# A change to a kernel

A Trainium2 kernel in Tile for eight cores. Each change is traced through the code before it is run; then its result is given, and at the end why.

## The inputs

From the reference program:

~~~python
D_MODEL = 1024
BATCH = 1
SEQ = 256
DEPTH = 1
HEAD_DIM = 64
N_HEADS_SB = 8
N_HEADS_MOBA = 8
D_SB = N_HEADS_SB * HEAD_DIM
D_MOBA = N_HEADS_MOBA * HEAD_DIM
SB_Q_BLOCK = 128
MOBA_BLOCK = 256
MOBA_TOPK = 3
MOBA_Q_CHUNK = 16
REL_BUCKETS = 32
REL_MAX_DIST = 128
N_EXPERTS = 32
TOP_K = 4
D_EXPERT = D_MODEL
SWIGLU_LIMIT = 7.0
SWIGLU_ALPHA = 1.702
RMS_EPS = 1e-6
IN_SPLIT_POINTS = (D_SB, 2 * D_SB, 3 * D_SB, 3 * D_SB + D_MOBA, 3 * D_SB + 2 * D_MOBA, 3 * D_SB + 3 * D_MOBA, 3 * D_SB + 3 * D_MOBA + D_MODEL)
D_IN_PROJ = 3 * D_SB + 3 * D_MOBA + 2 * D_MODEL
kernel_name = "hybrid_stickbreak_moba_moe_block"
_gather_blocks = jax.vmap(jax.vmap(lambda blk, idx: blk[idx]))
_drawn_inputs = setup_float32
def setup_float32(seed: int = 0) -> dict:
    key = jax.random.key(0)
    ks = jax.random.split(key, 15)
    f32 = jnp.float32
    nrm = lambda k, shape, s: jax.random.normal(k, shape, f32) * s
    return {
        "x": nrm(ks[0], (BATCH, SEQ, D_MODEL), 1.0),
        "norm_mix_g": 1.0 + nrm(ks[1], (DEPTH, D_MODEL), 0.02),
        "w_in": nrm(ks[2], (DEPTH, D_MODEL, D_IN_PROJ), D_MODEL ** -0.5),
        "w_proj_sb": nrm(ks[3], (DEPTH, D_SB, D_MODEL), D_SB ** -0.5),
        "w_proj_moba": nrm(ks[4], (DEPTH, D_MOBA, D_MODEL), D_MOBA ** -0.5),
        "w_out": nrm(ks[5], (DEPTH, D_MODEL, D_MODEL), D_MODEL ** -0.5),
        "rel_bias": nrm(ks[6], (REL_BUCKETS, N_HEADS_MOBA), 0.5),
        "norm_ffn_g": 1.0 + nrm(ks[7], (DEPTH, D_MODEL), 0.02),
        "w_router": nrm(ks[8], (DEPTH, D_MODEL, N_EXPERTS), D_MODEL ** -0.5),
        "b_router": nrm(ks[9], (DEPTH, N_EXPERTS), 0.01),
        "w_gate_up": nrm(ks[10], (DEPTH, N_EXPERTS, D_MODEL, 2 * D_EXPERT), D_MODEL ** -0.5),
        "b_gate_up": nrm(ks[11], (DEPTH, N_EXPERTS, 2 * D_EXPERT), 0.02),
        "w_down": nrm(ks[12], (DEPTH, N_EXPERTS, D_EXPERT, D_MODEL), D_EXPERT ** -0.5),
        "b_down": nrm(ks[13], (DEPTH, N_EXPERTS, D_MODEL), 0.02),
        "norm_final_g": 1.0 + nrm(ks[14], (D_MODEL,), 0.02),
    }
def setup_float32(seed=0):
    import zlib
    import numpy as np
    out = dict(_drawn_inputs(seed))
    spreads = {}
    factors = {'b_gate_up': 5.383, 'b_down': 6.134, 'norm_final_g': 2.876}
    for name, (base, spread) in spreads.items():
        noise = np.random.default_rng([zlib.crc32(name.encode()), seed]).standard_normal(out[name].shape)
        drawn = base * np.exp(spread * noise) if base else spread * noise
        out[name] = __import__('jax').numpy.asarray(drawn.astype(out[name].dtype))
    for name, factor in factors.items():
        out[name] = (out[name] * factor).astype(out[name].dtype)
    return out
def setup_inputs():
    return {k: jnp.asarray(v).astype(jnp.bfloat16) for k, v in setup_float32(0).items()}
~~~

## The kernel

This version passes the check below.

~~~python
import math
import numpy as np
import ml_dtypes
import concourse.bass as bass
from concourse import mybir
from concourse.kernels.custom_comms.mesh import tile_mesh_einops_device
BF = mybir.dt.bfloat16
F32 = mybir.dt.float32
A = mybir.AluOpType
AF = mybir.ActivationFunctionType
AX = mybir.AxisListType
G8 = [list(range(8))]
C8 = ("core_a", "core_b", "hbm")
NEG = -1.0e30
NW = 32
CAP = 64
DEPTH = 3
HPT = BF
def input_shard_spec():
    return {
        "w_gate_up": (None, C8, None, None),
        "b_gate_up": (None, C8, None),
        "w_down": (None, C8, None, None),
        "b_down": (None, C8, None),
        "w_proj_sb": (None, None, C8),
        "w_proj_moba": (None, None, C8),
        "w_out": (None, C8, None),
        "rel_bias": (None, C8),
    }
def _buckets():
    n = np.arange(256)
    nf = np.maximum(n, 1).astype(np.float32)
    large = 16 + (np.log(nf / np.float32(16)) / np.float32(math.log(8)) * np.float32(16)).astype(np.int32)
    large = np.minimum(large, 31)
    return np.where(n < 16, n, large)
def _consts():
    i = np.arange(128)
    ident = np.eye(128, dtype=np.float32)
    ntri = -(i[:, None] >= i[None, :]).astype(np.float32)
    nones = -np.ones((128, 128), np.float32)
    zmask = np.where(i[:, None] >= i[None, :], np.float32(NEG), np.float32(0))
    tris = (i[:, None] < i[None, :]).astype(np.float32)
    ones = np.ones((128, 128), np.float32)
    iota = np.broadcast_to(np.arange(1, CAP + 1, dtype=np.float32)[None, :], (128, CAP))
    flip = np.ascontiguousarray(ident[::-1])
    cb = np.concatenate([ident, ntri, nones, zmask, tris, ones, flip, iota], axis=1).astype(ml_dtypes.bfloat16)
    oh = np.zeros((33, 384), np.float32)
    b = _buckets()
    for j in range(256):
        oh[b[255 - j], j] = 1.0
    oh[32, 256:] = NEG
    tok = (i % 64) // 2
    bo = (tok[:, None] == tok[None, :]).astype(np.float32) / 1024
    bt = (tok[:, None] == (i % 32)[None, :]).astype(np.float32) / 1024
    cf = np.concatenate([ident, bo, bt], axis=1).astype(np.float32)
    return cb, oh.astype(ml_dtypes.bfloat16), cf
def kernel(tc, ins, outs):
    nc = tc.nc
    out = outs[0]
    cb_np, oh_np, cf_np = _consts()
    cb_d = nc.inline_tensor(cb_np, name="cb_const")
    oh_d = nc.inline_tensor(oh_np, name="oh_const")
    cf_d = nc.inline_tensor(cf_np, name="cf_const")
    pid = nc.partition_id()
    w_in = ins["w_in"]
    x = ins["x"]
    with tc.sbuf_pool(name="wpool", bufs=NW) as wpool, tc.sbuf_pool(name="main", bufs=1) as sb:
        xs = sb.tile([128, 2, 1024], BF, name="xs", tag="A4")
        wi = sb.tile([128, 8, 640], BF, name="wi", tag="D10")
        cb = sb.tile([128, 128 * 7 + CAP], BF, name="cb")
        gm = sb.tile([128, 8], BF, name="gm")
        gf = sb.tile([128, 8], BF, name="gf")
        wv = w_in[0].rearrange("(k p) c -> p k c", p=128)
        def wi_load(eng, src, dst, n=64):
            eng.dma_start(out=wi[:, :, dst:dst + n], in_=wv[:, :, bass.ds(pid * n + src, n)])
        nc.sync.dma_start(out=xs[:, 0, :], in_=x[0, 0:128, :])
        nc.scalar.dma_start(out=cb[:], in_=cb_d[:, :])
        nc.sync.dma_start(out=xs[:, 1, :], in_=x[0, 128:256, :])
        nc.gpsimd.dma_start(out=gm[:], in_=ins["norm_mix_g"][0].rearrange("(k p) -> p k", p=128), allow_slow_non_contiguous=True)
        rb = sb.tile([33, 1], BF, name="rb")
        oh = sb.tile([33, 384], BF, name="oh")
        nc.vector.memset(rb[:], 1.0)
        wi_load(nc.sync, 0, 0)
        wi_load(nc.scalar, 1536, 64)
        wi_load(nc.sync, 512, 128)
        wi_load(nc.scalar, 2048, 192)
        nc.gpsimd.dma_start(out=rb[0:32, :], in_=ins["rel_bias"][:, :])
        nc.gpsimd.dma_start(out=oh[:], in_=oh_d[:, :])
        wi_load(nc.sync, 1024, 256)
        wi_load(nc.sync, 2560, 320)
        wi_load(nc.sync, 3072, 384, 128)
        wi_load(nc.sync, 4096, 512, 128)
        ident = cb[:, 0:128]
        ntri = cb[:, 128:256]
        nones = cb[:, 256:384]
        zmask = cb[:, 384:512]
        tris = cb[:, 512:640]
        ones = cb[:, 640:768]
        flip = cb[:, 768:896]
        iota = cb[:, 896:896 + CAP]
        wp = sb.tile([128, 8, 128], BF, name="wp")
        wo = sb.tile([128, 1024], BF, name="wo")
        wr = sb.tile([128, 8, 32], BF, name="wr")
        cf = sb.tile([128, 384], F32, name="cf")
        xo = sb.tile([128, 256], BF, name="xo")
        gfb = sb.tile([128, 256], BF, name="gfb")
        gnb = sb.tile([128, 256], BF, name="gnb")
        brb = sb.tile([32, 32], BF, name="brb")
        bgu = sb.tile([4, 2048], BF, name="bgu")
        bdn = sb.tile([4, 1024], BF, name="bdn")
        def late_loads():
            nc.sync.dma_start(out=wp[0:64], in_=ins["w_proj_sb"][0].rearrange("(r p) c -> p r c", p=64))
            nc.sync.dma_start(out=wp[64:128], in_=ins["w_proj_moba"][0].rearrange("(r p) c -> p r c", p=64))
            nc.sync.dma_start(out=wo[:], in_=ins["w_out"][0])
            nc.gpsimd.dma_start(out=cf[:], in_=cf_d[:, :])
            nc.gpsimd.dma_start(out=wr[:], in_=ins["w_router"][0].rearrange("(k p) e -> p k e", p=128))
            nc.gpsimd.dma_start(out=gf[:], in_=ins["norm_ffn_g"][0].rearrange("(k p) -> p k", p=128), allow_slow_non_contiguous=True)
            xg = x[0, bass.ds(pid * 32, 32)].rearrange("t (u j f) -> u t j f", u=2, j=2)
            for u in range(2):
                lo = u * 64
                nc.gpsimd.dma_start(out=xo[lo:lo + 64, :], in_=xg[u])
                gsrc = ins["norm_ffn_g"][0, u * 512:(u + 1) * 512].rearrange("(j f) -> j f", j=2)
                nc.gpsimd.dma_start(out=gfb[lo:lo + 64, :], in_=gsrc.unsqueeze(0).broadcast_to([32, 2, 256]))
                gsrc = ins["norm_final_g"][u * 512:(u + 1) * 512].rearrange("(j f) -> j f", j=2)
                nc.gpsimd.dma_start(out=gnb[lo:lo + 64, :], in_=gsrc.unsqueeze(0).broadcast_to([32, 2, 256]))
            nc.gpsimd.dma_start(out=brb[:], in_=ins["b_router"][0:1, :].broadcast_to([32, 32]))
            nc.gpsimd.dma_start(out=bgu[:], in_=ins["b_gate_up"][0])
            nc.gpsimd.dma_start(out=bdn[:], in_=ins["b_down"][0])
        wch = {}
        stream = []
        def wload(key, src, shape):
            t = wpool.tile(shape, BF, name="wt", tag="w")
            d = nc.sync.dma_start(out=t[:], in_=src)
            if len(stream) >= DEPTH:
                tc.add_manual_dep(d.ins, stream[-DEPTH].ins.name, mybir.DependencyInfo(mybir.DependencyClass.Sync, mybir.DependencyReason.DATA))
            stream.append(d)
            wch[key] = t
        def load_gu(e):
            gu = ins["w_gate_up"][0, e].rearrange("(k p) c -> p k c", p=128)
            for k in range(8):
                wload(("g", e, k), gu[:, k, :], [128, 2048])
        def load_dn(e):
            dn = ins["w_down"][0, e].rearrange("(k p) c -> p k c", p=128)
            for u in range(2):
                for f4 in range(2):
                    wload(("d", e, u, f4), dn[:, 4 * f4:4 * f4 + 4, u * 512:(u + 1) * 512], [128, 4, 512])
        late_loads()
        for e in ("g0", "g1", "d0", "g2", "d1"):
            (load_gu if e[0] == "g" else load_dn)(int(e[1]))
        tiny = sb.tile([1, 8], F32, name="tiny")
        nc.vector.memset(tiny[:], 0.0)
        nc.scalar.activation(tiny[:, 0:1], tiny[:, 1:2], AF.Softplus)
        onesf = sb.tile([128, 128], F32, name="onesf")
        nc.vector.memset(onesf[:], 1.0)
        mh = sb.tile([128, 2], F32, name="mh")
        nc.vector.memset(mh[:], -0.5)
        dram_t = nc.dram_tensor("toep_scratch", [1, 384], BF, kind="Internal")
        with tc.psum_pool(name="psA", bufs=8) as ps:
            def pst(n, dt=F32, p=128):
                return ps.tile([p, n], dt, name="pt", tag="ps")
            xnT = sb.tile([128, 8, 256], BF, name="xnT", tag="C4")
            sq = sb.tile([128, 1024], BF, name="sq", tag="sq")
            ss = sb.tile([128, 2], F32, name="ss")
            rx = sb.tile([128, 2], F32, name="rx")
            for a in range(2):
                nc.scalar.activation(sq[:], xs[:, a, :], AF.Square, accum_out=ss[:, a:a + 1])
            for a in range(2):
                for k4 in range(2):
                    tp = pst(512, BF)
                    for k in range(4):
                        nc.tensor.transpose(tp[:, k * 128:(k + 1) * 128], xs[:, a, (k4 * 4 + k) * 128:(k4 * 4 + k + 1) * 128], ident)
                    nc.vector.tensor_tensor(out=xnT[:, k4 * 4:k4 * 4 + 4, a * 128:(a + 1) * 128], in0=tp[:].rearrange("p (k t) -> p k t", k=4), in1=gm[:, k4 * 4:k4 * 4 + 4].unsqueeze(2).broadcast_to([128, 4, 128]), op=A.mult)
            nc.gpsimd.tensor_scalar(out=ss[:], in0=ss[:], scalar1=1.0 / 1024, scalar2=1e-6, op0=A.mult, op1=A.add)
            nc.gpsimd.tensor_tensor(out=rx[:], in0=ss[:], in1=mh[:], op=A.pow)
            dg = sb.tile([128, 256], F32, name="dg")
            for a in range(2):
                nc.vector.tensor_scalar(out=dg[:, a * 128:(a + 1) * 128], in0=ident, scalar1=rx[:, a:a + 1], scalar2=None, op0=A.mult)
            q_ps, k_ps = pst(256), pst(256)
            v_ps = pst(256)
            for k in range(8):
                nc.tensor.matmul(q_ps[:], lhsT=wi[:, k, 0:128], rhs=xnT[:, k, :], start=k == 0, stop=k == 7)
            rb_ps = pst(256)
            nc.tensor.matmul(rb_ps[:], lhsT=onesf[:], rhs=dg[:], start=True, stop=True)
            rB = sb.tile([128, 256], F32, name="rB")
            nc.vector.tensor_copy(rB[:], rb_ps[:])
            for k in range(8):
                nc.tensor.matmul(k_ps[:], lhsT=wi[:, k, 128:256], rhs=xnT[:, k, :], start=k == 0, stop=k == 7)
            qT = sb.tile([128, 256], BF, name="qT")
            kT = sb.tile([128, 256], BF, name="kT")
            nc.vector.scalar_tensor_tensor(out=qT[:], in0=q_ps[:], scalar=0.125, in1=rB[:], op0=A.mult, op1=A.mult)
            nc.vector.tensor_tensor(out=kT[:], in0=k_ps[:], in1=rB[:], op=A.mult)
            tb_ps = pst(512)
            nc.tensor.matmul(tb_ps[0:1, 0:384], lhsT=rb[:], rhs=oh[:], start=True, stop=True)
            tb = sb.tile([1, 384], BF, name="tb")
            nc.vector.tensor_copy(tb[:], tb_ps[0:1, 0:384])
            nc.scalar.dma_start(out=dram_t[:, :], in_=tb[:])
            toep = sb.tile([128, 256], BF, name="toep")
            tsrc = bass.AP(tensor=dram_t, offset=0, ap=[[1, 128], [1, 256]])
            nc.scalar.dma_start(out=toep[:], in_=tsrc)
            z_ps = pst(512)
            blk = [(0, 0), (0, 1), (1, 1)]
            for i, (kb, qb) in enumerate(blk):
                o = z_ps[:, i * 128:(i + 1) * 128]
                diag = kb == qb
                nc.tensor.matmul(o, lhsT=kT[0:64, kb * 128:(kb + 1) * 128], rhs=qT[0:64, qb * 128:(qb + 1) * 128], start=i == 0, stop=not diag, skip_group_check=True)
                if diag:
                    nc.tensor.matmul(o, lhsT=ident, rhs=zmask, start=False, stop=True, skip_group_check=True)
            s_ps = pst(512)
            nc.tensor.matmul(s_ps[:, 0:128], lhsT=qT[64:128, 0:128], rhs=kT[64:128, 0:128], start=True, stop=False, skip_group_check=True)
            nc.tensor.matmul(s_ps[:, 128:384], lhsT=qT[64:128, 128:256], rhs=kT[64:128, :], start=False, stop=False, skip_group_check=True)
            for a in range(2):
                for k in range(8):
                    nc.tensor.matmul(v_ps[:, a * 128:(a + 1) * 128], lhsT=xnT[:, k, a * 128:(a + 1) * 128], rhs=wi[:, k, 256:384], start=k == 0, stop=k == 7)
            vt = sb.tile([128, 2, 128], BF, name="vt")
            for a in range(2):
                nc.vector.tensor_scalar(out=vt[:, a, :], in0=v_ps[:, a * 128:(a + 1) * 128], scalar1=rx[:, a:a + 1], scalar2=None, op0=A.mult)
            sp = sb.tile([128, 384], BF, name="sp")
            spf = sb.tile([128, 384], F32, name="spf")
            spl = sb.tile([128, 384], BF, name="spl")
            nc.scalar.activation(sp[:], z_ps[:, 0:384], AF.Softplus)
            nc.scalar.activation(spf[:], z_ps[:, 0:384], AF.Softplus)
            nc.scalar.activation(tiny[:, 2:3], tiny[:, 1:2], AF.Exp)
            nc.vector.tensor_tensor(out=spl[:], in0=spf[:], in1=sp[:], op=A.subtract)
            for s_, last in ((sp, False), (spl, True)):
                nc.tensor.matmul(z_ps[:, 0:128], lhsT=ntri, rhs=s_[:, 0:128], start=False, stop=last, skip_group_check=True)
                nc.tensor.matmul(z_ps[:, 128:256], lhsT=ntri, rhs=s_[:, 128:256], start=False, stop=False, skip_group_check=True)
                nc.tensor.matmul(z_ps[:, 128:256], lhsT=nones, rhs=s_[:, 256:384], start=False, stop=last, skip_group_check=True)
                nc.tensor.matmul(z_ps[:, 256:384], lhsT=ntri, rhs=s_[:, 256:384], start=False, stop=last, skip_group_check=True)
            nc.tensor.matmul(s_ps[:, 0:128], lhsT=flip, rhs=toep[:, 128:256], start=False, stop=True, skip_group_check=True)
            nc.tensor.matmul(s_ps[:, 128:384], lhsT=flip, rhs=toep[:], start=False, stop=True, skip_group_check=True)
            mx = sb.tile([128, 2], F32, name="mx")
            sm = sb.tile([128, 2], F32, name="sm")
            pr = sb.tile([128, 384], BF, name="pr")
            rng = [(0, 128), (128, 384)]
            for a, (lo, hi) in enumerate(rng):
                nc.vector.tensor_reduce(out=mx[:, a:a + 1], in_=s_ps[:, lo:hi], axis=AX.X, op=A.max, negate=True)
                nc.scalar.activation(pr[:, lo:hi], s_ps[:, lo:hi], AF.Exp, bias=mx[:, a:a + 1], accum_out=sm[:, a:a + 1])
            at = sb.tile([128, 384], BF, name="at")
            nc.scalar.activation(at[:], z_ps[:, 0:384], AF.Exp)
            nc.vector.reciprocal(sm[:], sm[:])
            for a, (lo, hi) in enumerate(rng):
                nc.vector.tensor_scalar(out=pr[:, lo:hi], in0=pr[:, lo:hi], scalar1=sm[:, a:a + 1], scalar2=None, op0=A.mult)
            pT_ps = pst(384, BF)
            for i in range(3):
                nc.tensor.transpose(pT_ps[:, i * 128:(i + 1) * 128], pr[:, i * 128:(i + 1) * 128], ident)
            pT = sb.tile([128, 384], BF, name="pT")
            nc.vector.tensor_copy(pT[:], pT_ps[:])
            y_ps = pst(256)
            y2_ps = pst(256)
            nc.tensor.matmul(y_ps[0:64, 0:256], lhsT=vt[:, 0, 0:64], rhs=at[:, 0:256], start=True, stop=False, skip_group_check=True)
            nc.tensor.matmul(y_ps[0:64, 128:256], lhsT=vt[:, 1, 0:64], rhs=at[:, 256:384], start=False, stop=True, skip_group_check=True)
            nc.tensor.matmul(y2_ps[64:128, 0:256], lhsT=vt[:, 0, 64:128], rhs=pT[:, 0:256], start=True, stop=False, skip_group_check=True)
            nc.tensor.matmul(y2_ps[64:128, 128:256], lhsT=vt[:, 1, 64:128], rhs=pT[:, 256:384], start=False, stop=True, skip_group_check=True)
            yT = sb.tile([128, 256], BF, name="yT")
            nc.scalar.copy(yT[0:64, :], y_ps[0:64, :])
            nc.vector.tensor_copy(yT[64:128, :], y2_ps[64:128, :])
            yall = sb.tile([128, 8, 256], BF, name="yall", tag="B4")
            tile_mesh_einops_device(tc, yall[:], yT[:], repeat="R p f -> S p R f", replica_groups=G8)
            g_ps = pst(512)
            for m in range(2):
                for k in range(8):
                    nc.tensor.matmul(g_ps[:, m * 256:(m + 1) * 256], lhsT=wi[:, k, 384 + m * 128:512 + m * 128], rhs=xnT[:, k, :], start=k == 0, stop=k == 7)
            ge = sb.tile([128, 512], F32, name="ge", tag="E2")
            nc.vector.tensor_tensor(out=ge[:].rearrange("p (m t) -> p m t", m=2), in0=g_ps[:].rearrange("p (m t) -> p m t", m=2), in1=rB[:].unsqueeze(1).broadcast_to([128, 2, 256]), op=A.mult)
            nc.scalar.activation(ge[:], ge[:], AF.Tanh, scale=0.5)
            m_ps = pst(256)
            m2_ps = pst(256)
            for r in range(8):
                nc.tensor.matmul(m_ps[:], lhsT=wp[0:64, r, :], rhs=yall[0:64, r, :], start=r == 0, stop=r == 7)
                nc.tensor.matmul(m2_ps[:], lhsT=wp[64:128, r, :], rhs=yall[64:128, r, :], start=r == 0, stop=r == 7)
            mg = sb.tile([128, 256], F32, name="mg")
            mg2 = sb.tile([128, 256], F32, name="mg2")
            mT = sb.tile([128, 256], BF, name="mT")
            nc.vector.scalar_tensor_tensor(out=mg[:], in0=ge[:, 0:256], scalar=1.0, in1=m_ps[:], op0=A.add, op1=A.mult)
            nc.vector.scalar_tensor_tensor(out=mg2[:], in0=ge[:, 256:512], scalar=1.0, in1=m2_ps[:], op0=A.add, op1=A.mult)
            nc.vector.tensor_tensor(out=mT[:], in0=mg[:], in1=mg2[:], op=A.add)
            hp = sb.tile([128, 2, 2, 512], HPT, name="hp", tag="A4")
            for hh in range(2):
                for a in range(2):
                    o_ps = pst(512)
                    nc.tensor.matmul(o_ps[:], lhsT=mT[:, a:a + 255:2], rhs=wo[:, hh * 512:(hh + 1) * 512], start=True, stop=True)
                    if a == 0:
                        nc.vector.tensor_copy(hp[:, hh, a, :], o_ps[:])
                    else:
                        nc.scalar.copy(hp[:, hh, a, :], o_ps[:])
            hrs = sb.tile([128, 256], HPT, name="hrs", tag="G2")
            for u in range(2):
                tile_mesh_einops_device(tc, hrs[u * 64:(u + 1) * 64, :], hp[:, u], reduce="R (S p) a (j f) -> S (p a j) f", op=A.add, strict_dest=False, sizes={"a": 2, "p": 16, "j": 2}, replica_groups=G8)
            wrf = sb.tile([128, 8, 32], F32, name="wrf")
            nc.gpsimd.tensor_tensor(out=wrf[:], in0=wr[:], in1=gf[:].unsqueeze(2).broadcast_to([128, 8, 32]), op=A.mult)
            h = sb.tile([128, 256], F32, name="h")
            nc.vector.scalar_tensor_tensor(out=h[:], in0=hrs[:], scalar=0.5, in1=xo[:], op0=A.mult, op1=A.add)
            ssh = sb.tile([128, 1], F32, name="ssh")
            nc.scalar.activation(sq[:, 0:256], h[:], AF.Square, accum_out=ssh[:])
            hT_ps = pst(256)
            for b in range(2):
                nc.tensor.transpose(hT_ps[:, b * 128:(b + 1) * 128], h[:, b * 128:(b + 1) * 128], cf[:, 0:128])
            rh_ps = pst(2)
            nc.tensor.matmul(rh_ps[:, 0:1], lhsT=cf[:, 128:256], rhs=ssh[:], start=True, stop=False, skip_group_check=True)
            nc.tensor.matmul(rh_ps[:, 1:2], lhsT=cf[:, 256:384], rhs=ssh[:], start=False, stop=True, skip_group_check=True)
            rh = sb.tile([128, 2], F32, name="rh")
            nc.vector.tensor_scalar(out=rh[:], in0=rh_ps[:], scalar1=1e-6, scalar2=None, op0=A.add)
            nc.gpsimd.tensor_tensor(out=rh[:], in0=rh[:], in1=mh[:], op=A.pow)
            hn = sb.tile([128, 256], BF, name="hn")
            hT = sb.tile([128, 256], F32, name="hT")
            nc.vector.tensor_copy(hT[:], hT_ps[:])
            nc.vector.scalar_tensor_tensor(out=hn[:], in0=h[:], scalar=rh[:, 0:1], in1=gfb[:], op0=A.mult, op1=A.mult)
            hall = sb.tile([128, 2, 2, 512], BF, name="hall", tag="C4")
            for u in range(2):
                tile_mesh_einops_device(tc, hall[:, u], hn[u * 64:(u + 1) * 64, :], repeat="R (p a j) f -> S (R p) a (j f)", sizes={"a": 2, "p": 16, "j": 2}, replica_groups=G8)
            l_ps = pst(32)
            for n, (u, j, b) in enumerate([(u, j, b) for u in range(2) for j in range(2) for b in range(2)]):
                lo = b * 128 + u * 64 + j
                nc.tensor.matmul(l_ps[0:32, :], lhsT=hT[:, lo:lo + 63:2], rhs=wrf[:, u * 4 + j * 2 + b, :], start=n == 0, stop=n == 7)
            lg = sb.tile([32, 32], F32, name="lg")
            nc.vector.scalar_tensor_tensor(out=lg[:], in0=l_ps[0:32, :], scalar=rh[0:32, 1:2], in1=brb[:], op0=A.mult, op1=A.add)
            m8 = sb.tile([32, 8], F32, name="m8")
            nc.vector.max(m8[:], lg[:])
            nm = sb.tile([32, 1], F32, name="nm")
            nc.vector.tensor_scalar(out=nm[:], in0=m8[:, 0:1], scalar1=-1.0, scalar2=None, op0=A.mult)
            el = sb.tile([32, 32], F32, name="el")
            nc.scalar.activation(el[:], lg[:], AF.Exp, bias=nm[:])
            sg = sb.tile([32, 1], F32, name="sg")
            eg = sb.tile([32, 32], F32, name="eg")
            nc.vector.scalar_tensor_tensor(out=eg[:], in0=lg[:], scalar=m8[:, 3:4], in1=el[:], op0=A.is_ge, op1=A.mult, accum_out=sg[:])
            nc.vector.reciprocal(sg[:], sg[:])
            gt = sb.tile([32, 32], F32, name="gt")
            nc.vector.tensor_scalar(out=gt[:], in0=eg[:], scalar1=sg[:], scalar2=None, op0=A.mult)
            gall = sb.tile([128, 2, 32], F32, name="gall")
            tile_mesh_einops_device(tc, gall[:], gt[:], repeat="R (p a) f -> S (R p) a f", sizes={"a": 2, "p": 16}, replica_groups=G8)
            gl = sb.tile([128, 2, 4], F32, name="gl")
            nc.vector.tensor_copy(gl[:], gall[:, :, bass.ds(pid * 4, 4)])
            mkb = sb.tile([128, 2, 4], BF, name="mkb")
            nc.vector.tensor_scalar(out=mkb[:], in0=gl[:], scalar1=0.0, scalar2=None, op0=A.is_gt)
            glb = sb.tile([128, 2, 4], BF, name="glb")
            nc.vector.tensor_copy(glb[:], gl[:])
            pos_ps = pst(8)
            nc.tensor.matmul(pos_ps[:, 0:8], lhsT=tris, rhs=mkb[:].rearrange("p a e -> p (a e)"), start=True, stop=False, skip_group_check=True)
            nc.tensor.matmul(pos_ps[:, 4:8], lhsT=ones, rhs=mkb[:, 0, :], start=False, stop=True, skip_group_check=True)
            pm = sb.tile([128, 8], F32, name="pm")
            nc.vector.scalar_tensor_tensor(out=pm[:], in0=pos_ps[:], scalar=1.0, in1=mkb[:].rearrange("p a e -> p (a e)"), op0=A.add, op1=A.mult)
            P = sb.tile([128, 2, 4, CAP], BF, name="P")
            nc.vector.tensor_tensor(out=P[:].rearrange("p a e c -> p (a e) c"), in0=iota.unsqueeze(1).broadcast_to([128, 8, CAP]), in1=pm[:].unsqueeze(2).broadcast_to([128, 8, CAP]), op=A.is_equal)
            hg = sb.tile([128, 8, 4 * CAP], BF, name="hg", tag="D10")
            for k2 in range(4):
                gp = pst(512)
                for kk in range(2):
                    k = k2 * 2 + kk
                    for a in range(2):
                        nc.tensor.matmul(gp[:, kk * 256:(kk + 1) * 256], lhsT=hall[:, k // 4, a, k % 4 * 128:k % 4 * 128 + 128], rhs=P[:, a].rearrange("p e c -> p (e c)"), start=a == 0, stop=a == 1, skip_group_check=True)
                if k2 % 2 == 0:
                    nc.vector.tensor_copy(hg[:, k2 * 2:k2 * 2 + 2, :], gp[:].rearrange("p (k c) -> p k c", k=2))
                else:
                    nc.scalar.copy(hg[:, k2 * 2:k2 * 2 + 2, :], gp[:].rearrange("p (k c) -> p k c", k=2))
            sel = sb.tile([4, 4, CAP], BF, name="sel")
            nc.vector.tensor_copy(sel[:], ident[0:4, 0:4].unsqueeze(2).broadcast_to([4, 4, CAP]))
            PT = sb.tile([128, 2, 256], BF, name="PT")
            gs_ps = pst(8)
            for pr2 in range(2):
                pt_ps = pst(256, BF)
                for a in range(2):
                    pv = P[:, a, 2 * pr2:2 * pr2 + 2, :].rearrange("p e c -> p (e c)")
                    nc.tensor.transpose(pt_ps[:, a * 128:(a + 1) * 128], pv, ident)
                nc.vector.tensor_copy(PT[:, pr2, :], pt_ps[:])
            for e in range(4):
                lo = (e % 2) * CAP
                for a in range(2):
                    nc.tensor.matmul(gs_ps[lo:lo + CAP, e:e + 1], lhsT=P[:, a, e, :], rhs=glb[:, a, e:e + 1], start=a == 0, stop=a == 1, skip_group_check=True)
            gsl = sb.tile([128, 2], F32, name="gsl")
            for e in range(4):
                lo = (e % 2) * CAP
                nc.vector.tensor_copy(gsl[lo:lo + CAP, e // 2:e // 2 + 1], gs_ps[lo:lo + CAP, e:e + 1])
        with tc.psum_pool(name="psB", bufs=1) as ps:
            yb = [sb.tile([128, 1024], BF, name=f"yb{i}") for i in range(2)]
            y2s = {}
            acs = {}
            def gate_up(e):
                hps = ps.tile([128, 16, CAP], F32, name="hps", tag="hps", bufs=2)
                for f in range(16):
                    nc.tensor.matmul(hps[:, f, :], lhsT=bgu[:, f * 128:(f + 1) * 128], rhs=sel[:, e, :], start=f % 8 == 0, stop=False, skip_group_check=True)
                for k in range(8):
                    wt = wch[("g", e, k)]
                    for f in range(16):
                        nc.tensor.matmul(hps[:, f, :], lhsT=wt[:, f * 128:(f + 1) * 128], rhs=hg[:, k, e * CAP:(e + 1) * CAP], start=False, stop=k == 7, skip_group_check=True)
                g5 = sb.tile([128, 8, CAP], F32, name="g5", tag="E2")
                uu = sb.tile([128, 8, CAP], F32, name="uu", tag="uu")
                th = sb.tile([128, 8, CAP], F32, name="th", tag="th")
                ac = sb.tile([128, 8, CAP], BF, name="ac", tag="ac", bufs=2)
                nc.vector.tensor_scalar(out=g5[:], in0=hps[:, 0:8, :], scalar1=7.0, scalar2=0.5, op0=A.min, op1=A.mult)
                nc.scalar.activation(th[:], g5[:], AF.Tanh, scale=1.702)
                nc.vector.tensor_scalar(out=uu[:], in0=hps[:, 8:16, :], scalar1=7.0, scalar2=-7.0, op0=A.min, op1=A.max)
                nc.vector.scalar_tensor_tensor(out=uu[:], in0=uu[:], scalar=1.0, in1=g5[:], op0=A.add, op1=A.mult)
                nc.vector.scalar_tensor_tensor(out=ac[:], in0=th[:], scalar=1.0, in1=uu[:], op0=A.add, op1=A.mult)
                acs[e] = ac
            def down(e, u):
                pr2, lo = e // 2, (e % 2) * CAP
                if (pr2, u) not in y2s:
                    y2s[(pr2, u)] = ps.tile([128, 512], F32, name="y2", tag=f"y2{u}")
                y2 = y2s[(pr2, u)]
                nc.tensor.matmul(y2[lo:lo + CAP, :], lhsT=sel[:, e, :], rhs=bdn[:, u * 512:(u + 1) * 512], start=True, stop=False, skip_group_check=True)
                for f in range(8):
                    nc.tensor.matmul(y2[lo:lo + CAP, :], lhsT=acs[e][:, f, :], rhs=wch[("d", e, u, f // 4)][:, f % 4, :], start=False, stop=f == 7, skip_group_check=True)
                if e % 2 == 1:
                    c = u * 512
                    nc.vector.tensor_scalar(out=yb[pr2][:, c:c + 256], in0=y2[:, 0:256], scalar1=gsl[:, pr2:pr2 + 1], scalar2=None, op0=A.mult)
                    nc.scalar.mul(yb[pr2][:, c + 256:c + 512], y2[:, 256:512], gsl[:, pr2:pr2 + 1])
            rs = sb.tile([128, 256], BF, name="rs")
            h2 = sb.tile([128, 256], F32, name="h2")
            ssf = sb.tile([128, 1], F32, name="ssf")
            def combine(u):
                acc = ps.tile([128, 2, 512], F32, name="acc", tag="acc")
                res = sb.tile([128, 2, 512], BF, name="res", tag=f"res{u}")
                for pr2 in range(2):
                    for a in range(2):
                        nc.tensor.matmul(acc[:, a, :], lhsT=PT[:, pr2, a * 128:(a + 1) * 128], rhs=yb[pr2][:, u * 512:(u + 1) * 512], start=pr2 == 0, stop=pr2 == 1)
                nc.vector.tensor_copy(res[:, 0, :], acc[:, 0, :])
                nc.scalar.copy(res[:, 1, :], acc[:, 1, :])
                lo = u * 64
                tile_mesh_einops_device(tc, rs[lo:lo + 64, :], res[:], reduce="R (S p) a (j f) -> S (p a j) f", op=A.add, strict_dest=False, sizes={"a": 2, "p": 16, "j": 2}, replica_groups=G8)
                nc.vector.tensor_tensor(out=h2[lo:lo + 64, :], in0=rs[lo:lo + 64, :], in1=h[lo:lo + 64, :], op=A.add)
                nc.scalar.activation(sq[lo:lo + 64, 0:256], h2[lo:lo + 64, :], AF.Square, accum_out=ssf[lo:lo + 64, :])
            gate_up(0)
            gate_up(1)
            down(0, 0)
            down(0, 1)
            load_gu(3)
            gate_up(2)
            down(1, 0)
            down(1, 1)
            load_dn(2)
            load_dn(3)
            gate_up(3)
            down(2, 0)
            down(2, 1)
            down(3, 0)
            combine(0)
            down(3, 1)
            combine(1)
            rf_ps = ps.tile([128, 1], F32, name="rf_ps", tag="y20")
            nc.tensor.matmul(rf_ps[:], lhsT=cf[:, 128:256], rhs=ssf[:], start=True, stop=True)
            rf = sb.tile([128, 1], F32, name="rf")
            nc.vector.tensor_scalar(out=rf[:], in0=rf_ps[:], scalar1=1e-6, scalar2=None, op0=A.add)
            nc.gpsimd.tensor_tensor(out=rf[:], in0=rf[:], in1=mh[:, 0:1], op=A.pow)
            fo = sb.tile([128, 256], BF, name="fo")
            nc.vector.scalar_tensor_tensor(out=fo[:], in0=h2[:], scalar=rf[:], in1=gnb[:], op0=A.mult, op1=A.mult)
            fall = sb.tile([128, 2, 2, 512], BF, name="fall", tag="B4")
            for u in range(2):
                tile_mesh_einops_device(tc, fall[:, u], fo[u * 64:(u + 1) * 64, :], repeat="R (p a j) f -> S (R p) a (j f)", sizes={"a": 2, "p": 16, "j": 2}, replica_groups=G8)
            ov = out[0].rearrange("(p a) (u d) -> u p a d", a=2, u=2)
            for u in range(2):
                (nc.sync if u else nc.scalar).dma_start(out=ov[u], in_=fall[:, u])
~~~

## The check

Each version is built for the chip and then run in the instruction-level simulator with its race detector on. The run must end, and the outputs must be finite and agree with the reference within bounds. A version can fail by a data race, a semaphore race, a deadlock, NaN or inf, wrong values, a read of memory that it has not written, or a refusal by the build. The simulator fills memory that was never written with NaN and refuses most reads of bytes that still belong to an earlier tile. Tile gives a tile its slot at its first write; tiles of one tag take their slots in the order in which the code first writes them, while other ready work may be reordered; a deadlock over slots is found when the kernel is built.

## Change 1, to the kernel above

~~~diff
--- before.py
+++ after.py
@@ -112,6 +112,7 @@
             nc.sync.dma_start(out=wp[0:64], in_=ins["w_proj_sb"][0].rearrange("(r p) c -> p r c", p=64))
             nc.sync.dma_start(out=wp[64:128], in_=ins["w_proj_moba"][0].rearrange("(r p) c -> p r c", p=64))
             nc.sync.dma_start(out=wo[:], in_=ins["w_out"][0])
+        def late_pool_loads():
             nc.gpsimd.dma_start(out=cf[:], in_=cf_d[:, :])
             nc.gpsimd.dma_start(out=wr[:], in_=ins["w_router"][0].rearrange("(k p) e -> p k e", p=128))
             nc.gpsimd.dma_start(out=gf[:], in_=ins["norm_ffn_g"][0].rearrange("(k p) -> p k", p=128), allow_slow_non_contiguous=True)
@@ -155,7 +156,11 @@
         mh = sb.tile([128, 2], F32, name="mh")
         nc.vector.memset(mh[:], -0.5)
         dram_t = nc.dram_tensor("toep_scratch", [1, 384], BF, kind="Internal")
-        with tc.psum_pool(name="psA", bufs=8) as ps:
+        yall = sb.tile([128, 8, 256], BF, name="yall", tag="B4")
+        hx = sb.tile([128, 8, 256], BF, name="hx", tag="F4")
+        hall = sb.tile([128, 2, 2, 512], BF, name="hall", tag="H4")
+        gall = sb.tile([128, 2, 32], F32, name="gall")
+        with tc.psum_pool(name="psA", bufs=8) as ps, tc.collective(replica_groups=G8, shared_outs=[yall[:], hx[:], hall[:], gall[:]], sems=4) as cc:
             def pst(n, dt=F32, p=128):
                 return ps.tile([p, n], dt, name="pt", tag="ps")
             xnT = sb.tile([128, 8, 256], BF, name="xnT", tag="C4")
@@ -171,10 +176,20 @@
                         nc.tensor.transpose(tp[:, k * 128:(k + 1) * 128], xs[:, a, (k4 * 4 + k) * 128:(k4 * 4 + k + 1) * 128], ident)
                     nc.vector.tensor_tensor(out=xnT[:, k4 * 4:k4 * 4 + 4, a * 128:(a + 1) * 128], in0=tp[:].rearrange("p (k t) -> p k t", k=4), in1=gm[:, k4 * 4:k4 * 4 + 4].unsqueeze(2).broadcast_to([128, 4, 128]), op=A.mult)
             nc.gpsimd.tensor_scalar(out=ss[:], in0=ss[:], scalar1=1.0 / 1024, scalar2=1e-6, op0=A.mult, op1=A.add)
-            nc.gpsimd.tensor_tensor(out=rx[:], in0=ss[:], in1=mh[:], op=A.pow)
+            powx = nc.gpsimd.tensor_tensor(out=rx[:], in0=ss[:], in1=mh[:], op=A.pow)
             dg = sb.tile([128, 256], F32, name="dg")
             for a in range(2):
                 nc.vector.tensor_scalar(out=dg[:, a * 128:(a + 1) * 128], in0=ident, scalar1=rx[:, a:a + 1], scalar2=None, op0=A.mult)
+            tb_ps = pst(512)
+            nc.tensor.matmul(tb_ps[0:1, 0:384], lhsT=rb[:], rhs=oh[:], start=True, stop=True)
+            tb = sb.tile([1, 384], BF, name="tb")
+            nc.vector.tensor_copy(tb[:], tb_ps[0:1, 0:384])
+            nc.gpsimd.dma_start(out=dram_t[:, :], in_=tb[:])
+            toep = sb.tile([128, 256], BF, name="toep")
+            tsrc = bass.AP(tensor=dram_t, offset=0, ap=[[1, 128], [1, 256]])
+            tload = nc.gpsimd.dma_start(out=toep[:], in_=tsrc)
+            with tc.issue_after(tload.ins):
+                late_pool_loads()
             q_ps, k_ps = pst(256), pst(256)
             v_ps = pst(256)
             for k in range(8):
@@ -189,14 +204,6 @@
             kT = sb.tile([128, 256], BF, name="kT")
             nc.vector.scalar_tensor_tensor(out=qT[:], in0=q_ps[:], scalar=0.125, in1=rB[:], op0=A.mult, op1=A.mult)
             nc.vector.tensor_tensor(out=kT[:], in0=k_ps[:], in1=rB[:], op=A.mult)
-            tb_ps = pst(512)
-            nc.tensor.matmul(tb_ps[0:1, 0:384], lhsT=rb[:], rhs=oh[:], start=True, stop=True)
-            tb = sb.tile([1, 384], BF, name="tb")
-            nc.vector.tensor_copy(tb[:], tb_ps[0:1, 0:384])
-            nc.scalar.dma_start(out=dram_t[:, :], in_=tb[:])
-            toep = sb.tile([128, 256], BF, name="toep")
-            tsrc = bass.AP(tensor=dram_t, offset=0, ap=[[1, 128], [1, 256]])
-            nc.scalar.dma_start(out=toep[:], in_=tsrc)
             z_ps = pst(512)
             blk = [(0, 0), (0, 1), (1, 1)]
             for i, (kb, qb) in enumerate(blk):
@@ -219,7 +226,7 @@
             spl = sb.tile([128, 384], BF, name="spl")
             nc.scalar.activation(sp[:], z_ps[:, 0:384], AF.Softplus)
             nc.scalar.activation(spf[:], z_ps[:, 0:384], AF.Softplus)
-            nc.scalar.activation(tiny[:, 2:3], tiny[:, 1:2], AF.Exp)
+            nc.scalar.activation(tiny[:, 2:3], spf[0:1, 0:1], AF.Exp)
             nc.vector.tensor_tensor(out=spl[:], in0=spf[:], in1=sp[:], op=A.subtract)
             for s_, last in ((sp, False), (spl, True)):
                 nc.tensor.matmul(z_ps[:, 0:128], lhsT=ntri, rhs=s_[:, 0:128], start=False, stop=last, skip_group_check=True)
@@ -254,8 +261,8 @@
             yT = sb.tile([128, 256], BF, name="yT")
             nc.scalar.copy(yT[0:64, :], y_ps[0:64, :])
             nc.vector.tensor_copy(yT[64:128, :], y2_ps[64:128, :])
-            yall = sb.tile([128, 8, 256], BF, name="yall", tag="B4")
-            tile_mesh_einops_device(tc, yall[:], yT[:], repeat="R p f -> S p R f", replica_groups=G8)
+            inc = cc.remote_dma_broadcast_einops(yall[:], yT[:], remote_sem=cc.sems[0], repeat="R p f -> S p R f")
+            cc.wait_inc(cc.sems[0], inc, acquire=[yall[:]])
             g_ps = pst(512)
             for m in range(2):
                 for k in range(8):
@@ -283,13 +290,17 @@
                         nc.vector.tensor_copy(hp[:, hh, a, :], o_ps[:])
                     else:
                         nc.scalar.copy(hp[:, hh, a, :], o_ps[:])
-            hrs = sb.tile([128, 256], HPT, name="hrs", tag="G2")
-            for u in range(2):
-                tile_mesh_einops_device(tc, hrs[u * 64:(u + 1) * 64, :], hp[:, u], reduce="R (S p) a (j f) -> S (p a j) f", op=A.add, strict_dest=False, sizes={"a": 2, "p": 16, "j": 2}, replica_groups=G8)
+            inc = 0
+            for u in range(2):
+                inc += cc.remote_dma_broadcast_einops(hx[u * 64:(u + 1) * 64], hp[:, u], remote_sem=cc.sems[1], rearrange="R (S p) a (j f) -> S (p a j) R f", sizes={"a": 2, "p": 16, "j": 2})
+            cc.wait_inc(cc.sems[1], inc, acquire=[hx[:]])
+            hr_ps = pst(256)
+            for r in range(8):
+                nc.tensor.matmul(hr_ps[:], lhsT=ident, rhs=hx[:, r, :], start=r == 0, stop=r == 7)
             wrf = sb.tile([128, 8, 32], F32, name="wrf")
             nc.gpsimd.tensor_tensor(out=wrf[:], in0=wr[:], in1=gf[:].unsqueeze(2).broadcast_to([128, 8, 32]), op=A.mult)
             h = sb.tile([128, 256], F32, name="h")
-            nc.vector.scalar_tensor_tensor(out=h[:], in0=hrs[:], scalar=0.5, in1=xo[:], op0=A.mult, op1=A.add)
+            nc.vector.scalar_tensor_tensor(out=h[:], in0=hr_ps[:], scalar=0.5, in1=xo[:], op0=A.mult, op1=A.add)
             ssh = sb.tile([128, 1], F32, name="ssh")
             nc.scalar.activation(sq[:, 0:256], h[:], AF.Square, accum_out=ssh[:])
             hT_ps = pst(256)
@@ -305,9 +316,9 @@
             hT = sb.tile([128, 256], F32, name="hT")
             nc.vector.tensor_copy(hT[:], hT_ps[:])
             nc.vector.scalar_tensor_tensor(out=hn[:], in0=h[:], scalar=rh[:, 0:1], in1=gfb[:], op0=A.mult, op1=A.mult)
-            hall = sb.tile([128, 2, 2, 512], BF, name="hall", tag="C4")
-            for u in range(2):
-                tile_mesh_einops_device(tc, hall[:, u], hn[u * 64:(u + 1) * 64, :], repeat="R (p a j) f -> S (R p) a (j f)", sizes={"a": 2, "p": 16, "j": 2}, replica_groups=G8)
+            inch = 0
+            for u in range(2):
+                inch += cc.remote_dma_broadcast_einops(hall[:, u], hn[u * 64:(u + 1) * 64, :], remote_sem=cc.sems[2], repeat="R (p a j) f -> S (R p) a (j f)", sizes={"a": 2, "p": 16, "j": 2})
             l_ps = pst(32)
             for n, (u, j, b) in enumerate([(u, j, b) for u in range(2) for j in range(2) for b in range(2)]):
                 lo = b * 128 + u * 64 + j
@@ -326,8 +337,9 @@
             nc.vector.reciprocal(sg[:], sg[:])
             gt = sb.tile([32, 32], F32, name="gt")
             nc.vector.tensor_scalar(out=gt[:], in0=eg[:], scalar1=sg[:], scalar2=None, op0=A.mult)
-            gall = sb.tile([128, 2, 32], F32, name="gall")
-            tile_mesh_einops_device(tc, gall[:], gt[:], repeat="R (p a) f -> S (R p) a f", sizes={"a": 2, "p": 16}, replica_groups=G8)
+            inc = cc.remote_dma_broadcast_einops(gall[:], gt[:], remote_sem=cc.sems[3], repeat="R (p a) f -> S (R p) a f", sizes={"a": 2, "p": 16})
+            cc.wait_inc(cc.sems[3], inc, acquire=[gall[:]])
+            cc.wait_inc(cc.sems[2], inch, acquire=[hall[:]])
             gl = sb.tile([128, 2, 4], F32, name="gl")
             nc.vector.tensor_copy(gl[:], gall[:, :, bass.ds(pid * 4, 4)])
             mkb = sb.tile([128, 2, 4], BF, name="mkb")
@@ -370,7 +382,9 @@
             for e in range(4):
                 lo = (e % 2) * CAP
                 nc.vector.tensor_copy(gsl[lo:lo + CAP, e // 2:e // 2 + 1], gs_ps[lo:lo + CAP, e:e + 1])
-        with tc.psum_pool(name="psB", bufs=1) as ps:
+        rx2 = sb.tile([128, 8, 256], BF, name="rx2", tag="B4")
+        fall = sb.tile([128, 2, 2, 512], BF, name="fall", tag="F4")
+        with tc.psum_pool(name="psB", bufs=1) as ps, tc.collective(replica_groups=G8, shared_outs=[rx2[:], fall[:]], sems=3) as cc:
             yb = [sb.tile([128, 1024], BF, name=f"yb{i}") for i in range(2)]
             y2s = {}
             acs = {}
@@ -404,7 +418,6 @@
                     c = u * 512
                     nc.vector.tensor_scalar(out=yb[pr2][:, c:c + 256], in0=y2[:, 0:256], scalar1=gsl[:, pr2:pr2 + 1], scalar2=None, op0=A.mult)
                     nc.scalar.mul(yb[pr2][:, c + 256:c + 512], y2[:, 256:512], gsl[:, pr2:pr2 + 1])
-            rs = sb.tile([128, 256], BF, name="rs")
             h2 = sb.tile([128, 256], F32, name="h2")
             ssf = sb.tile([128, 1], F32, name="ssf")
             def combine(u):
@@ -416,8 +429,12 @@
                 nc.vector.tensor_copy(res[:, 0, :], acc[:, 0, :])
                 nc.scalar.copy(res[:, 1, :], acc[:, 1, :])
                 lo = u * 64
-                tile_mesh_einops_device(tc, rs[lo:lo + 64, :], res[:], reduce="R (S p) a (j f) -> S (p a j) f", op=A.add, strict_dest=False, sizes={"a": 2, "p": 16, "j": 2}, replica_groups=G8)
-                nc.vector.tensor_tensor(out=h2[lo:lo + 64, :], in0=rs[lo:lo + 64, :], in1=h[lo:lo + 64, :], op=A.add)
+                inc = cc.remote_dma_broadcast_einops(rx2[lo:lo + 64], res[:], remote_sem=cc.sems[u], rearrange="R (S p) a (j f) -> S (p a j) R f", sizes={"a": 2, "p": 16, "j": 2})
+                cc.wait_inc(cc.sems[u], inc, acquire=[rx2[lo:lo + 64]])
+                rr = ps.tile([128, 256], F32, name="rr", tag="hps", bufs=2)
+                for r in range(8):
+                    nc.tensor.matmul(rr[lo:lo + 64, :], lhsT=ident[lo:lo + 64, lo:lo + 64], rhs=rx2[lo:lo + 64, r, :], start=r == 0, stop=r == 7)
+                nc.vector.tensor_tensor(out=h2[lo:lo + 64, :], in0=rr[lo:lo + 64, :], in1=h[lo:lo + 64, :], op=A.add)
                 nc.scalar.activation(sq[lo:lo + 64, 0:256], h2[lo:lo + 64, :], AF.Square, accum_out=ssf[lo:lo + 64, :])
             gate_up(0)
             gate_up(1)
@@ -443,9 +460,10 @@
             nc.gpsimd.tensor_tensor(out=rf[:], in0=rf[:], in1=mh[:, 0:1], op=A.pow)
             fo = sb.tile([128, 256], BF, name="fo")
             nc.vector.scalar_tensor_tensor(out=fo[:], in0=h2[:], scalar=rf[:], in1=gnb[:], op0=A.mult, op1=A.mult)
-            fall = sb.tile([128, 2, 2, 512], BF, name="fall", tag="B4")
-            for u in range(2):
-                tile_mesh_einops_device(tc, fall[:, u], fo[u * 64:(u + 1) * 64, :], repeat="R (p a j) f -> S (R p) a (j f)", sizes={"a": 2, "p": 16, "j": 2}, replica_groups=G8)
+            inc = 0
+            for u in range(2):
+                inc += cc.remote_dma_broadcast_einops(fall[:, u], fo[u * 64:(u + 1) * 64, :], remote_sem=cc.sems[2], repeat="R (p a j) f -> S (R p) a (j f)", sizes={"a": 2, "p": 16, "j": 2})
+            cc.wait_inc(cc.sems[2], inc, acquire=[fall[:]])
             ov = out[0].rearrange("(p a) (u d) -> u p a d", a=2, u=2)
             for u in range(2):
                 (nc.sync if u else nc.scalar).dma_start(out=ov[u], in_=fall[:, u])
~~~

### Trace

1. Hunks, in the diff's order.
 - `late_loads` is split. Three sync loads stay, and the gpsimd loads (cf, wr, gf, xo, gfb, gnb, brb, bgu, bdn) move to `late_pool_loads`.
 - yall (B4), hx (new tag F4, [128,8,256] BF), hall (new tag H4, formerly C4) and gall are made before psA. A collective with 4 semaphores opens.
 - `powx` names an instruction.
 - The tb/toep block moves ahead of q, its DMAs move from scalar to gpsimd, and `late_pool_loads` follows under `issue_after(tload.ins)`.
 - The dummy Exp reads `spf[0:1, 0:1]`.
 - The yall gather becomes a broadcast plus wait on sems[0].
 - The hp reduce becomes a broadcast into hx, a wait on sems[1] and 8 identity matmuls into hr_ps. hrs (G2) goes, and h reads hr_ps.
 - hall uses sems[2] and gall uses sems[3], with both waits after gall's send.
 - rx2 (B4) and fall (F4) are made before psB, with a second collective of 3 semaphores.
 - rs goes. combine broadcasts res into rx2 and sums it in rr (tag hps).
 - fall uses sems[2].

2. Moved loads. Are all nine targets written before they are read? `late_pool_loads()` is called before q_ps. The first readers are wrf (wr, gf), h (xo), the hT transposes (cf), hn (gfb), lg (brb), gate_up (bgu), down (bdn) and fo (gnb), all later in the code. `pid`, `x` and the tiles exist when the function runs. This closes.

3. toep. `tb_ps` needs rb and oh, which are loaded on gpsimd before this point. gpsimd stores tb to dram_t and then reads it back overlapped: element (p, j) is at p+j, at most 127+255 = 382, below 384. Queue order alone would not make this safe, because the Trainium skill's DMA page says that a DMA reading what an earlier one wrote needs the earlier one's completion semaphore. The tile dependency is on the named `dram_t` in both lines, so a wait can be generated. The queue's identity does not alter the two access patterns. The NoSync edges point from tload to later loads on Pool, and tload depends on none of those, so there is no cycle.

4. Dummy Exp. `spf[0,0]` is Softplus of a masked diagonal entry (i>=j gives NEG), about 0, and Exp gives about 1. spf is written one line above. It is finite, and tiny[:, 2:3] is not used.

5. psA slots (8, one bank each). First writes now run tp×4, tb, q, rb, k, z, s, v, pT, y, y2, g, m, m2, o×4, hr, hT, rh, and so on. z is the ninth write and takes a tp's slot, whose reader is the earlier xnT multiply. s and v take further tp slots. pT can take the fourth tp's or tb's slot, each with a reader that does not need pT. hr_ps follows four o_ps tiles, whose copies into hp precede the broadcast. It then waits on remote data, while everything needed to send hp is already past. No slot cycle appears.

6. First exchange. Rank R's yT goes to `yall[:, R, :]`, the layout that `yall[0:64, r, :]` expects. The acquire on yall precedes the reading matmuls. sems[0] has this one use.

7. hx. `hp[:, u]` is [128, 2, 512]. S=8 and p=16 give 128 rows; a=2, j=2, f=256. The destination row is p*4+a*2+j, 64 rows, with R=8 and f=256, matching `hx[u*64:(u+1)*64]`. Both increments are summed before one wait on sems[1], so both halves are required. Loop: r=0 has start, r=3 adds, r=7 stops. ident is BF [128,128] and hx is BF; the output is 256 fp32 = 1 KiB, inside one bank. The sum is fp32 in PSUM, at least as accurate as the old BF hrs. The row order equals the old "(p a j)". The h op reads one PSUM input and one SBUF input on VectorE, which is legal.

8. hall and gall. Are increments mixed? They use separate semaphores, 2 and 3. Both waits stand before `gl` and before the hg matmuls. hall has its own slot, so peers cannot overwrite xnT in C4. gall's layout is unchanged.

9. Second collective. rx2 takes yall's slot and fall takes hx's. Could a peer write rx2 while this core still reads yall? yall's last readers are the m_ps/m2_ps matmuls and hx's are the hr matmuls, both before the new shared outputs. The tiles are handed to `shared_outs`, whose readiness signal is the guard; its internals are left out. No local work on yall or hx waits on the second collective, so readiness cannot be circular.

10. combine. psB banks: hps is 16*64*4 = 4096 B, 2 banks, times 2 buffers = 4; y20 and y21 take 2; acc is 4096 B, 2 banks. The total is 8. rr is 1 KiB inside an hps slot. hps order is gate_up 0, 1, 2, 3, then rr, rr, and each prior tile is read by th/uu before reuse. u=0 uses partitions 0:64. u=1 uses lhsT `ident[64:128, 64:128]`, rhs rows 64:128 and output rows 64:128: row and column tile 64, aligned. The r=0 start clears only that bank and those quadrants. h2 reads exactly the written half of rr. The wait is on sems[u], one use each. down(3,1) after combine(0) reuses neither rr nor rx2.

11. fall. Both increments precede the sems[2] wait, and the acquire covers both output DMAs. fo is complete before the sends.

12. SBUF. Does +8192 B fit? wpool is 32*4096 = 131072. main, per partition:
 - A4 4096, D10 10240, cb 1920, gm/gf/rb/oh 864, wp+wo 4096, wr 512, cf 1536, xo/gfb/gnb 1536, brb 64, bgu 4096, bdn 2048: 31008.
 - tiny/onesf/mh 576, C4 4096, sq 2048, ss/rx 64, dg+rB 2048, qT+kT 1024, tb+toep 1280, vt 512, sp/spf/spl 3072, mx/sm 64, pr/at/pT 2304, yT 512: 48608.
 - B4 4096, E2 2048, mg/mg2/mT 2560, wrf 1024, h 1024, ssh/rh 64, hn 512, hT 1024, router tiles 608, gall 256, small tiles 128: 61952.
 - P 1024, sel 512, PT 1024, gsl 32, yb 4096, uu+th 4096, ac 2048, h2 1024, ssf/rf 64, res 4096, fo 512: 80480.
 - F4+H4 8192: 88672.
 The sum is 219744. The passing version has hrs and rs (1024) in place of F4 and H4, so 212576 printed bytes.

13. The Trainium skill's SBUF page gives 224 KiB active, 229376, and about 208 KiB, 212992, after the descriptor scratch. The new sum is 6752 over the second figure and 9632 under the first. The passing version also ran `tile_mesh_einops_device(... reduce ...)`, which must hold eight partials of [64,256] BF somewhere: 8*256*2 = 4096 B per partition if in SBUF. With that, the passing version would hold 216672, already above 212992, and those buffers vanish now. Where the helper stages them is left out, so this total cannot be settled: the change mainly makes receive space explicit, but a strict 208 KiB limit would refuse it.

14. Weighing. Layouts, semaphore counts, banks and slots close. The riskiest new access is the remote write into rx2 over yall's slot, closed by its place in `shared_outs` after the last yall read. The remaining doubt is SBUF space, a build refusal if staging formerly lay outside SBUF. The forecast is a pass, with that refusal as the main alternative.

Verdict before the run: it passes the check (chance of passing: 66 in 100).

### Result

The version was refused by the build.

~~~text
ValueError: Not enough space for pool "main" with 86.59375 kb per partition, max_allocated=0 in MemoryType.SB. There was 79.84375 kb per partition left
Pool allocated at kernel.py:77
~~~

## Trying a fix

Steps 12 and 13 found this: main's 88672 bytes are the message's 86.59375 kb, against 79.84375 kb (81760) left, 6912 too many. The added hx and hall slots did it. Slots idle in the second phase (C4, wp, wo) can hold yb, uu and th, freeing 8192 bytes.

~~~diff
--- before.py
+++ after.py
@@ -99,6 +99,6 @@
         flip = cb[:, 768:896]
         iota = cb[:, 896:896 + CAP]
-        wp = sb.tile([128, 8, 128], BF, name="wp")
-        wo = sb.tile([128, 1024], BF, name="wo")
+        wp = sb.tile([128, 8, 128], BF, name="wp", tag="uu")
+        wo = sb.tile([128, 1024], BF, name="wo", tag="th")
         wr = sb.tile([128, 8, 32], BF, name="wr")
         cf = sb.tile([128, 384], F32, name="cf")
@@ -386,5 +386,6 @@
         fall = sb.tile([128, 2, 2, 512], BF, name="fall", tag="F4")
         with tc.psum_pool(name="psB", bufs=1) as ps, tc.collective(replica_groups=G8, shared_outs=[rx2[:], fall[:]], sems=3) as cc:
-            yb = [sb.tile([128, 1024], BF, name=f"yb{i}") for i in range(2)]
+            ybt = sb.tile([128, 2, 1024], BF, name="ybt", tag="C4")
+            yb = [ybt[:, i, :] for i in range(2)]
             y2s = {}
             acs = {}
~~~

Main falls to 80480 bytes, 1280 under the 81760 left. wp and wo are 2048 bytes each, as uu and th are; ybt fills xnT's 4096. Their first writes follow the last reads by matmuls, which need nothing of the second phase, so no slot cycle arises. The risk is a second fault in the two collectives, which the refusal hid: a race, or the reuse of B4 and F4. A pass is likelier than not. Chance of passing: 68 in 100.

The patched version passed the check.

The run confirms that the smaller "main" fits and that the refusal hid no second fault which this check finds; the patched version was not run on a chip. The patch cures the fault, since the bytes are really shared. It keeps all of the change and gives up no overlap that the printed data flow allowed: uu, th and ybt already depended on results of the matmuls that last read wp, wo and xnT. The two savings passed together, and both are needed.

## Why change 1 failed

Every open SBUF pool shares one budget per partition. The Trainium skill's SBUF page gives about 208 KiB (212992 B) after the descriptor scratch; wpool and the space left for "main" come to 212832 B, 160 B lower. Before the change "main" needed 81504 B, which left 256 B. The new tags F4 and H4 add 8192 B, and dropping hrs and rs returns 1024 B, so the growth is 7168 B.

On a chip. The build refuses this version, so no program exists and nothing reaches a chip.

The trace in hindsight. Step 13 went wrong. Step 12 had added up the tiles of "main" correctly, and step 13 found the excess over 212992 B. It then set the excess aside by supposing that `tile_mesh_einops_device(... reduce ...)` held 4096 B of staging in SBUF, so that the passing kernel would stand at 216672 B. No printed line gives such staging, and by the message's total the passing kernel had only 256 B left for it. The passing kernel's own 212576 B lay 416 B below the skill page's figure, a strong sign that this limit binds, and a growth of 7168 B could not fit under it. The 224 KiB also weighed there is the active size before the scratch is taken off.

Step 10 says that th and uu read each `hps` tile; in the code `g5` and `uu` read it, and th reads `g5`. Its slot argument stands all the same. Step 8's "hall has its own slot" held, and step 12 charged that slot's 4096 B. Step 14 did name this refusal as the main alternative to a pass. The patched version passed with the collectives as the change wrote them.

To carry over. When a change adds tiles or tags, here for received data, in a kernel that already nearly fills SBUF, add up in bytes the pools that are open together and hold the sum to the figure after the DMA scratch, about 208 KiB on trn2. An excess should not be excused by buffers that no printed line shows.
